# A change to a kernel

A Trainium2 kernel in raw Bass. Each change is traced through the code before it is run; then its result is given, and at the end why.

## The inputs

From the reference program:

~~~python
D_MODEL = 1024
BATCH = 1
SEQ = 512
DEPTH = 1
HG_HEADS = 8
HG_HEAD_DIM = 128
HG_WIDTH = HG_HEADS * HG_HEAD_DIM
HG_CHUNK = 64
LRU_WIDTH = D_MODEL
LRU_HEADS = 8
LRU_HEAD_DIM = LRU_WIDTH // LRU_HEADS
LRU_CONV = 4
LRU_C = 8.0
CONV_WIDTH = D_MODEL
CONV_KERNEL = 31
N_BRANCH = 3
D_FF = 2816
MIX_COLS = (4 * HG_WIDTH) + (2 * LRU_WIDTH) + (2 * CONV_WIDTH) + (N_BRANCH * D_MODEL)
_first_inputs = first_inputs
_narrow_inputs = first_inputs
GRID_W = 64
CTX_LEN = 256
A_HEADS = 8
A_HEAD_DIM = 64
D_A = A_HEADS * A_HEAD_DIM
LORA_W = 64
LORA_A = 64
LORA_G = 128
B_HEADS = 8
B_HEAD_DIM = 64
D_B = B_HEADS * B_HEAD_DIM
WIN_H = 8
WIN_W = 16
N_EXPERTS = 16
N_GROUPS = 4
EXPERTS_PER_GROUP = N_EXPERTS // N_GROUPS
TOP_K = 2
D_EXPERT = 512
RMS_EPS = 1e-6
GN_EPS = 64e-5
IN_SPLITS = (D_A, D_A, D_A, 2 * LORA_W, 2 * LORA_A, LORA_G, D_B, D_B, D_B, D_MODEL, D_MODEL)
IN_COLS = sum(IN_SPLITS)
IN_OFFSETS = tuple(int(o) for o in np.cumsum(IN_SPLITS)[:-1])
def setup_inputs(seed=0):
    out = dict(first_inputs(seed))
    for name, value in second_inputs(seed + 1).items():
        if name != "x":
            out[name + "_2"] = value
    return out
def setup_inputs(seed=0):
    import zlib
    import numpy as np
    out = dict(_drawn_inputs(seed))
    spreads = {}
    factors = {'cv_dw_b': 3.132,
     'cv_ln_g': 4.837,
     'cv_ln_b': 4.827,
     'ctx_2': 8.0,
     'c_ctx_2': 8.0,
     'mod_b_2': 8.0,
     'norm1_g_2': 8.0,
     'norm2_g_2': 37.686,
     'rw_w0_2': 43.512,
     'rw_w_lora_b_2': 64.0,
     'rw_a0_2': 64.0,
     'rw_a_lora_b_2': 64.0,
     'rw_k_k_2': 64.0,
     'rw_k_a_2': 64.0,
     'rw_r_k_2': 3.138,
     'rw_ln_g_2': 64.0,
     'rw_ln_b_2': 64.0,
     'na_q_g_2': 8.0,
     'na_k_g_2': 8.0,
     'na_rpb_2': 8.0,
     'proj_b_2': 7.306,
     'router_bias_2': 8.0}
    for name, (base, spread) in spreads.items():
        noise = np.random.default_rng([zlib.crc32(name.encode()), seed]).standard_normal(out[name].shape)
        drawn = base * np.exp(spread * noise) if base else spread * noise
        out[name] = jnp.asarray(drawn.astype(out[name].dtype))
    for name, factor in factors.items():
        out[name] = (out[name] * factor).astype(out[name].dtype)
    return out
~~~

## The kernel

This version passes the check below. Parts that the changes do not touch are left out, as marked.

~~~python
from contextlib import ExitStack
import numpy as np
import concourse.bass as bass
from concourse import mybir
ALU = mybir.AluOpType
ACT = mybir.ActivationFunctionType
AX = mybir.AxisListType
F32 = mybir.dt.float32
U32 = mybir.dt.uint32
F32R = mybir.dt.float32r
P = 128
T = 512
# ... lines 13 to 15 left out
DT = D // P
# ... lines 17 to 40 left out
PARTS = [("ffn1_in", 2 * FT), ("ffn1_out", FT), ("hq0", 3), ("hv0", 4), ("hv1", 4),
         ("hgrn", 3 * HEADS - 3), ("lru", 4 * DT), ("merge", 6 * DT),
         ("mix_out", DT), ("ffn2_in", 2 * FT), ("ffn2_out", FT), ("in2", 23), ("v2", 4),
         ("gates", 2 * DT), ("proj", DT), ("out2", DT)]
# ... lines 45 to 50 left out
SPLIT_AT = {}
_at = 0
for _n, _c in PARTS:
    if _n in ("ffn1_in", "ffn1_out", "hv0", "hq0", "hv1", "hgrn", "lru", "ffn2_in", "ffn2_out", "merge", "mix_out", "in2", "v2", "gates", "proj", "out2"):
        SPLIT_AT[_n] = _at
# ... lines 56 to 73 left out
def hybrid_block_kernel(nc, stream, par, x_t, mod_w, c_rows, vbias, gate_w, masks, ctx_t, rpb, router_w, lora, experts, spill, gates_dram, xs_dram, ys_dram, out):
    ctx = ExitStack()
    with ctx:
# ... lines 77 to 114 left out
        WHI = {"hv0": whi_h, "hq0": whi_h, "hv1": whi_h, "hgrn": whi_h, "lru": whi_h, "in2": whi2, "v2": whi2, "gates": whi2, "proj": whi3, "out2": whi3}
# ... lines 116 to 137 left out
        w_lo = sem("w_lo")
# ... lines 139 to 160 left out
        def split_lo(pool, part, j, i=0, per=0):
            s = (SLAB_AT[part] + j) % RING
            pool.wait_ge(w_hi, i * per + (SPLIT_AT[part] + j + 1))
            pool.tensor_tensor(ring_r[:, s, :, :], ring[:, s, :, :], f(WHI.get(part, whi)[:, s, :, :]), ALU.subtract).then_inc(w_lo, 1)
        def use_split(pe, part, j, i=0, per=0):
            s = (SLAB_AT[part] + j) % RING
            pe.wait_ge(w_lo, i * per + (SPLIT_AT[part] + j + 1))
# ... lines 168 to 402 left out
        def ffn_pool(pool, n):
            part = f"ffn{n + 1}_in"
            with pool.Fori(0, 3 * FT // 4) as i:
                for j in range(4):
                    split_lo(pool, part, j, i, 4)
            for j in range(3 * FT // 4 * 4, 3 * FT):
                split_lo(pool, part, j)
# ... lines 410 to 457 left out
        def hgrn_pool(pool):
# ... lines 459 to 464 left out
            for j in range(3):
                split_lo(pool, "hq0", j)
# ... lines 467 to 469 left out
            for g in range(2):
                for j in range(4):
                    split_lo(pool, f"hv{g}", j)
            for h in range(1, HEADS):
                for n in range(3):
                    split_lo(pool, *head_slab(h, n))
            for j in range(4):
                split_lo(pool, "lru", j)
# ... lines 478 to 779 left out
        def lru_pool(pool):
# ... lines 781 to 786 left out
            pool.wait_ge(w_lo, SPLIT_AT["merge"] + 4)
            for j in range(4, 6 * DT):
                split_lo(pool, "merge", j)
# ... lines 790 to 792 left out
            for j in range(DT):
                split_lo(pool, "mix_out", j)
# ... lines 795 to 894 left out
        def lru_dve(dve):
# ... lines 896 to 899 left out
            dve.wait_ge(w_lo, SPLIT_AT["lru"] + 4)
            def channels(j, last):
                own = lambda name: dve.wait_ge(s, lv.at(j, name))
                tap = lambda name, t: pv[:, bass.ds(j + (PAR_AT[name] + t * DT), 1)]
                ahead = (lambda n: split_lo(dve, "merge", n)) if last else (lambda n: split_lo(dve, "lru", 4 + n, j, 4))
# ... lines 905 to 1156 left out
        def block2_pool(pool):
# ... lines 1158 to 1162 left out
            for j in range(23):
                split_lo(pool, "in2", j)
            for j in range(4):
                split_lo(pool, "v2", j)
# ... lines 1167 to 1348 left out
        def na_pool(pool):
# ... lines 1350 to 1368 left out
            for n in range(GATES):
                split_lo(pool, "gates", n)
# ... lines 1371 to 2146 left out
        def rwkv_out_act(act):
# ... lines 2148 to 2152 left out
            act.wait_ge(xd.sem, xd.at(0, "cen"))
            act.activation(ysq, yrows, ACT.Square).then_inc(s, 1)
            act.wait_ge(xd.sem, xd.at(0, "var"))
            act.activation(gst[:, 2, :], gst[:, 1, :], ACT.Sqrt, bias=eps[:, 4:5], scale=1.0 / L).then_inc(s, 1)
            for q in range(4):
                act.wait_ge(xe.sem, xe.at(0, f"g{q}"))
                act.activation(gat[:, q, :], psum[:, q, :], ACT.Copy).then_inc(s, 1)
            for c in range(8):
                act.wait_ge(xe.sem, xe.at(0, f"t{c}"))
                act.activation(ya[:, :, c * L:(c + 1) * L], bd(psum[:, 6 + c % 2, 0:4 * L]), ACT.Copy).then_inc(s, 1)
                if c < 4:
                    act.wait_ge(xd.sem, xd.at(0, "b3"))
                    split_hi(act, "proj", c)
        def rwkv_out_dve(dve):
            s = xd.sem
            own = lambda n: dve.wait_ge(s, xd.at(0, n))
            dve.wait_ge(dve_s.sem, dve_s.end())
            dve.tensor_reduce(gst[:, 0, :], yrows, AX.X, ALU.add).then_inc(s, 1)
            own("sum")
            dve.tensor_scalar(gst[:, 0, :], gst[:, 0, :], 1.0 / L, None, ALU.mult).then_inc(s, 1)
            own("mu")
            dve.tensor_tensor(yrows, yrows, gst[:, 0, :].unsqueeze(2).to_broadcast([P, 32, L]), ALU.subtract).then_inc(s, 1)
            def weighted(q):
                dve.tensor_tensor(rk3[:, q % 2, :], Z[:, q, 0:T], Z[:, 4 + q, 0:T], ALU.mult).then_inc(s, 1)
                own(f"p{q}")
                dve.tensor_scalar(rk3[:, q % 2, :], rk3[:, q % 2, :], col("r_k", q), None, ALU.mult).then_inc(s, 1)
            def bonus(q):
                dve.wait_ge(xe.sem, xe.at(0, f"b{q}"))
                dve.tensor_tensor(bon[:, q, :], psum[:, 4 + q % 2, :], Z[:, 8 + q, 0:T], ALU.mult).then_inc(s, 1)
            weighted(0)
            weighted(1)
            dve.wait_ge(xa.sem, xa.at(0, "sq"))
            dve.tensor_reduce(gst[:, 1, :], ysq, AX.X, ALU.add).then_inc(s, 1)
            bonus(0)
            weighted(2)
            bonus(1)
            weighted(3)
            bonus(2)
            bonus(3)
            dve.wait_ge(xa.sem, xa.at(0, "std"))
            dve.reciprocal(gst[:, 3, :], gst[:, 2, :]).then_inc(s, 1)
            own("is")
            dve.wait_ge(xz, 2)
            for c in range(8):
                if c >= 2:
                    dve.wait_ge(xe.sem, xe.at(0, f"t{c - 2}"))
                for h in range(2):
                    r = slice(64 * h, 64 * h + 64)
                    dve.tensor_tensor(ybd[c % 2][r, :, 64 - 64 * h:128 - 64 * h], yacc[r, c, :, :], gst[r, 3, 4 * c:4 * c + 4].unsqueeze(2).to_broadcast([64, 4, L]),
                                      ALU.mult).then_inc(s, 1)
            split_lo(dve, "proj", 0)
            split_lo(dve, "proj", 1)
            dve.wait_ge(xa.sem, xa.at(0, "c7"))
            for q in range(4):
                dve.scalar_tensor_tensor(ya[:, q, :], ya[:, q, :], col("ln_g", q), bon[:, q, :], ALU.mult, ALU.add).then_inc(s, 1)
            split_lo(dve, "proj", 2)
            for q in range(4):
                own(f"f{q}")
                dve.scalar_tensor_tensor(ya[:, q, :], ya[:, q, :], col("ln_b", q), gat[:, q, :], ALU.add, ALU.mult).then_inc(ye.sem, 1)
        def rwkv_out_pool(pool):
            pool.wait_ge(dve_s.sem, dve_s.end())
            pool.dma_start(gate_a[:, :, :], gates_dram[:, 0::2, :]).then_inc(gates_in[0], 16)
            for n in range(2):
                pool.memset(ybd[n], 0.0).then_inc(xz, 1)
        merged2 = mem[:, 0:DT * T].rearrange("p (m t) -> p m t", t=T)
        gs = mem[:, DT * T:DT * T + 4 * T].rearrange("p (b s t) -> p b s t", b=2, s=2)
        m2d = Steps(sem("merge2_dve"), "a b s")
        reloaded = sem("reloaded")
        ybh = part_of_mem("ybh", 65 * T, [4, T])
        ybl = part_of_mem("ybl", N0, [4, T])
        yah = part_of_mem("yah", 40 * T, [4, T])
        yal = part_of_mem("yal", 15 * TA, [4, T])
        m2h = xn_r
        m2l = part_of_mem("m2l", 0, [DT, T])
        m2x_act = Steps(sem("merge2_x_hi"), "b0 b1 b2 b3 a0 a1 a2 a3")
        m2x_pool = Steps(sem("merge2_x_lo"), "b0 b1 b2 b3")
        m2y_dve = sem("merge2_y_lo")
        def merge2_pool(pool):
            for q in range(4):
                pool.wait_ge(m2x_act.sem, m2x_act.at(0, f"b{q}"))
# ... lines 2233 to 2240 stand in the diff
            pe.wait_ge(xe.sem, xe.end(1))
            pe.wait_ge(xa.sem, xa.at(0, "c7"))
            pe.wait_ge(m2x_pool.sem, m2x_pool.end(1))
            def branch(w, bank, b, high, low):
                for k in range(4):
                    ins = product(pe, psum[:, bank + b, :], w, 4 * b + k, high[:, k, :], low[:, k, :], k == 0, k == 3)
                return ins
            for m in range(4):
                branch(use_split(pe, "proj", m), 2 * m, 1, ybh, ybl)
            pe.wait_ge(m2y_dve, 4)
            for m in range(DT):
                bank = 2 * (m % 4)
                if m >= 4:
                    pe.wait_ge(m2d.sem, m2d.at(m - 4, "b"))
                w = use_split(pe, "proj", m)
                if m >= 4:
                    branch(w, bank, 1, ybh, ybl)
                branch(w, bank, 0, yah, yal).then_inc(slab_used, 1)
            pe.wait_ge(m2d.sem, m2d.end(8))
            for m in range(DT):
                w = use_split(pe, "out2", m)
                for k in range(DT):
                    if m == 0:
                        pe.wait_ge(x_lo, INPUT_AT["merged2"] + k + 1)
                    ins = product(pe, psum[:, m, :], w, k, m2h[:, k, :], m2l[:, k, :], k == 0, k == DT - 1)
                ins.then_inc(slab_used, 1)
                if m >= 2:
                    norm_sum(pe, 5, m - 2)
            norm_sum(pe, 5, DT - 2)
            norm_sum(pe, 5, DT - 1)
        def merge2_act(act):
            for q in range(4):
                act.wait_ge(ye.sem, q + 1)
                act.activation(yah[:, q, :], ya[:, q, :], ACT.Copy).then_inc(m2x_act.sem, 1)
            def high(m):
                act.wait_ge(m2d.sem, m2d.at(m, "s"))
                act.activation(m2h[:, m, :], merged2[:, m, :], ACT.Copy, scale=0.5).then_inc(x_hi, 1)
            def next_slab(j):
                if j < DT:
                    split_hi(act, "proj", j)
                else:
                    split_hi(act, "out2", j - DT)
            for m in range(DT):
                if m:
                    high(m - 1)
                next_slab(m + 4)
            high(DT - 1)
        def merge2_dve(dve):
            s = m2d.sem
            split_lo(dve, "proj", 3)
            for q in range(4):
                dve.wait_ge(m2x_act.sem, m2x_act.at(0, f"a{q}"))
                dve.tensor_tensor(yal[:, q, :], ya[:, q, :], f(yah[:, q, :]), ALU.subtract).then_inc(m2y_dve, 1)
            def low(m):
                dve.wait_ge(x_hi, INPUT_AT["merged2"] + m + 1)
                dve.scalar_tensor_tensor(m2l[:, m, :], merged2[:, m, :], 0.5, f(m2h[:, m, :]),
                                         ALU.mult, ALU.subtract).then_inc(x_lo, 1)
            for m in range(DT):
                if m == 0:
                    for b in range(2):
                        dve.wait_ge(gates_in[b], 16)
                dve.wait_ge(slab_used, SLAB_AT["proj"] + m + 1)
                if m >= 2:
                    dve.wait_ge(s, m2d.at(m - 2, "s"))
                for b, tanh in enumerate((gate_a, xn)):
                    dve.scalar_tensor_tensor(gs[:, m % 2, b, :], tanh[:, m, :], 1.0, psum[:, 2 * (m % 4) + b, :],
                                             ALU.add, ALU.mult).then_inc(s, 1)
                dve.wait_ge(s, m2d.at(m, "b"))
# ... lines 2309 to 2314 stand in the diff
                dve.wait_ge(slab_used, SLAB_AT["out2"] + m + 1)
                dve.scalar_tensor_tensor(resid[:, m, :], psum[:, m, :], modv[:, 2 * DT + m, 0:1], resid[:, m, :],
                                         ALU.mult, ALU.add).then_inc(resid_ready, 1)
                for j in FIRST_LO[m]:
                    dve.wait_ge(e_hi, j + 1)
                    dve.tensor_tensor(er_r[:, j, :], er[:, j, :], f(eh[:, j, :]), ALU.subtract).then_inc(e_lo_dve, 1)
        shared_at = lambda first, n: shared[:, first:first + n]
        rw = shared_at(0, 160)
        tri = shared_at(160, P)
        rt = [shared_at(288 + 64 * n, 64) for n in range(18)]
        oh2 = shared_at(1440, 128)
        ohx = shared_at(1568, 128)
        r16 = [shared_at(1696 + 16 * n, 16) for n in range(8)]
        cmp = shared_at(1824, 112)
        iotab = shared_at(1936, 8)
        eidf = shared_at(1944, 8)
        g8 = shared_at(1952, 8)
        s8 = shared_at(1960, 8)
        slot_i = sb("slot_i", [P, 8], U32)
        eid_i = sb("eid_i", [P, 8], U32)
        RS_ = 12
        ER0 = 21 * T
        er = part_of_mem("er", ER0, [RS_, D], F32)
        er_r = part_of_mem("er_r", ER0, [RS_, D])
        eh = part_of_mem("eh", ER0 + RS_ * D, [RS_, D])
        xt = part_of_mem("xt", 0, [4, D], F32)
        xs = part_of_mem("xs", 4 * D, [D], F32)[:, :]
        xbh = [part_of_mem(f"xbh{n}", 6 * D + 2 * n * D, [DT, P]) for n in range(2)]
        xbl = [part_of_mem(f"xbl{n}", 6 * D + (2 * n + 1) * D, [DT, P]) for n in range(2)]
        sig_t = nc.alloc_sbuf_tensor_at("sig_t", [P, T], F32, offset=place["ring"])
        hid_t = nc.alloc_sbuf_tensor_at("hid_t", [P, T], F32, offset=place["ring"] + 4 * T)
        hh = nc.alloc_sbuf_tensor_at("hh", [P, 4, P], F32R, offset=place["ring"] + 8 * T)
        hl = nc.alloc_sbuf_tensor_at("hl", [P, 4, P], F32R, offset=place["ring"] + 12 * T)
        y_t = nc.alloc_sbuf_tensor_at("y_t", [P, D], F32, offset=place["ring"] + 16 * T)
        yg = [part_of_mem("yg0", 0, [4, D], F32), xn[:, :, :].rearrange("p (t a) c -> p t (a c)", t=4)]
        router_in = sem("router_in")
        router_pe = sem("router_pe")
        logits_out = sem("router_logits")
        router_act = sem("router_act")
        rank_pe = sem("rank_pe")
        tri_ready = sem("tri_ready")
        xt_pe = sem("xt_pe")
        xt_ready = sem("xt_ready")
        scattered = sem("scattered")
        rs = Steps(sem("router_dve"), "lg den score sel hi lo top mid lo1 sec grp best eqg pick mxg ing pen mul msel "
                   + " cut ".join(f"mx{n} eq{n} w{n} pk{n} oh{n}" for n in range(2)) + " chosen cs sum inv gate "
                   + "e128 iob pos cnt o1 o2 o3 cum t16 base rel ge m1 m2 slot sm sv sx gm gv ec es em ei")
        e_in = [sem(f"e_in{r}") for r in range(RS_)]
        e_hi = sem("e_hi")
        e_lo_dve = sem("e_lo_dve")
        e_used = sem("e_used")
        xs_in = sem("xs_in")
        xT_done = sem("xT_done")
        xh_done = sem("xh_done")
        xl_done = sem("xl_done")
        sig_done = sem("sig_done")
        sg_done = sem("sg_done")
        h_done = sem("h_done")
        hT_done = sem("hT_done")
        hh_done = sem("hh_done")
        hl_done = sem("hl_done")
        y_out = sem("y_out")
        y_st = sem("y_st")
        y_in = [sem(f"y_in{t}") for t in range(4)]
        mix1 = sem("moe_mix1")
        mix2 = sem("moe_mix2")
        back_pe = sem("back_pe")
        out_ready = sem("out_ready")
        stored = sem("stored")
        LAST = NB - 1
        is_block = lambda b, n: isinstance(b, int) and b == n
        def first_slab(b):
            return b * 12 - 4
        def weight(kind, e, j):
            return experts[bass.ds(e * 12 + (j + 4 * kind), 1), :, :].rearrange("a p d -> p (a d)")
        def moe_sync(sp):
            sp.wait_ge(m2d.sem, m2d.end(8))
            for j in range(8):
                sp.dma_start(er[:, j, :], weight(j // 4, 0, j % 4)).then_inc(e_in[j], 16)
            def load(slot, src):
# ... lines 2395 to 2870 left out
def lay_out(inputs):
# ... lines 2872 to 2891 left out
    proj = np.concatenate([i["proj_a_2"][0], i["proj_b_2"][0]])
    parts.append(gates.transpose(1, 0, 2, 3, 4).reshape(-1, P, SLAB, P))
    parts.append(k_slabs(proj))
# ... lines 2895 to 2942 left out
~~~

## The check

Each version is built for the chip and then run in the instruction-level simulator with its race detector on. The run must end, and the outputs must be finite and agree with the reference within bounds. A version can fail by a data race, a semaphore race, a deadlock, NaN or inf, wrong values, a read of memory that it has not written, or a refusal by the build. The simulator fills memory that was never written with NaN and refuses most reads of bytes that still belong to an earlier tile.

## Change 1, to the kernel above

~~~diff
--- before.py
+++ after.py
@@ -2233,8 +2233,7 @@
                 pool.tensor_tensor(ybl[:, q, :], yb[:, q, :], f(ybh[:, q, :]), ALU.subtract).then_inc(m2x_pool.sem, 1)
             pool.wait_ge(ye.sem, 4)
             pool.dma_start(resid[:, :, :], spill).then_inc(reloaded, 16)
-            for j in range(4, DT):
-                split_lo(pool, "proj", j)
+            pool.wait_ge(w_lo, SPLIT_AT["proj"] + DT)
             for j in range(DT):
                 split_lo(pool, "out2", j)
         def merge2_pe(pe):
@@ -2309,6 +2308,8 @@
                 dve.tensor_tensor(merged2[:, m, :], gs[:, m % 2, 0, :], gs[:, m % 2, 1, :], ALU.add).then_inc(s, 1)
                 if m:
                     low(m - 1)
+                if m < 4:
+                    split_lo(dve, "proj", m + 4)
             low(DT - 1)
             dve.wait_ge(reloaded, 16)
             for m in range(DT):
~~~

### Trace

1. The diff has two hunks.
 - Hunk 1, `merge2_pool`: the loop `split_lo(pool, "proj", j)` for j = 4..7 goes, and `pool.wait_ge(w_lo, SPLIT_AT["proj"] + DT)` stands in its place. It touches `w_lo`, `w_hi` and ring slots.
 - Hunk 2, `merge2_dve`: after `low(m - 1)`, each m < 4 runs `split_lo(dve, "proj", m + 4)`. It touches `ring`, `ring_r`, `whi3`, `w_hi` and `w_lo`.

2. Coverage and constants. D = 1024 and P = 128, so DT = 8. m = 0,1,2,3 gives slabs 4,5,6,7. Slabs 0, 1 and 2 are split in `rwkv_out_dve` and slab 3 at the head of `merge2_dve`. Each of the eight is split once. PARTS has `("proj", DT)` directly before `out2`, so with B = SPLIT_AT["proj"], the new wait is for B+8, which is the count before out2's first increment. No index leaves the part.

3. Can another increment meet a wait on `w_lo`? The Vector queue now adds B+1..B+8 in program order. The pool stays at its wait for B+8 before adding for out2 slab 0. Without that wait the pool could add early for PE's `use_split(pe, "proj", m)`; with it, the value B+m+1 can come only from the split of slab m. The old handover from slab 3 on Vector to slab 4 on the pool is gone, and the new handover has an explicit wait. The handover from gates to proj is upstream and unchanged.

4. Does Vector wait on ScalarE while ScalarE waits on Vector? ScalarE runs `next_slab(4)` before any `high`. At Vector m = 0, slab 4 needs `w_hi` B+5, which needs no `m2d` step. At m = 1, `low(0)` needs `high(0)`, which needs step s of m = 0, already issued; `next_slab(5)` follows and serves the split of slab 5. At m = 3, `low(2)` needs `high(2)`, which needs s of m = 2, and `next_slab(7)` comes straight after. No `high(m)` is needed for the split at m: ScalarE has only `high(m-1)` in front of slab m+4. This closes.

5. Does PE wait on Vector in a circle? PE first uses slabs 0..3 for branch 1, with `w_lo` to B+4, all split before Vector's loop. It then waits `m2y_dve` 4, also produced before the loop, and runs branch 0 for m = 0..3 without any `m2d` wait. So `slab_used` rises by 4 independently. At m = 4 it waits for b of m = 0 and `w_lo` B+5; both come from Vector's trip 0. Vector at m = 4 waits for PE's use of slab 4. For PE m = 7 the needs are b of m = 3 and B+8, both from Vector's trip 3. Vector m = 7 comes later.

6. Might ring refill close a circle? The load code and RING are left out. If the ring were as small as four slots, slab 4+m would need PE's use of slab m, which Vector's trip m has already waited for through `slab_used` proj+m+1. A larger ring asks for less. No cycle appears.

7. Pool neighbours: the DMA of `spill` into `resid` is issued before the new wait, so `reloaded` reaches 16 regardless. Vector waits on it only after its loop, so the pool's wait cannot hold it up. Out2 splits begin after trip 3; ScalarE's `next_slab(8)` comes at its m = 4 after `high(3)`, needing s of m = 3, which precedes slab 7's split. PE reaches out2 later still.

8. Memory order of the new Vector access: it reads `ring` and `whi3` and writes `ring_r`. `split_lo` contains `wait_ge(w_hi, B+m+5)`, so ScalarE's high part is complete. PE's reads are behind `w_lo`, attached to the subtract itself. The pool's `ye.sem` wait, which used to stand before these splits, is not lost in effect: Vector made those `ye` increments itself, and PE has consumed their products before trip 0. A later load over the slot is behind PE's use.

9. Vector neighbours: `low` reads `merged2` and writes `m2l`, with its own waits retained; `gs` reuse keeps `m2d.at(m - 2, "s")`. The split touches neither. Per the Trainium skill's VectorE page, a same-engine read-after-write needs a semaphore; the split reads nothing Vector has just produced, since its inputs come from the load and ScalarE. SBUF operands of a subtract are legal there, as slabs 0..3 show by the same form.

10. Weighing: the riskiest new access is the split of slab 7 at trip 3, closed by `w_hi` B+8 following `high(2)`, with the handover closed by the pool's wait for B+8. No fault is met; the forecast is a pass.

Verdict before the run: it passes the check (chance of passing: 91 in 100).

### Result

The version passed the check.

## Why change 1 passed

A near version failed with a semaphore race:

~~~text
SemaphoreRace: PE (I-17517) waits for semaphore $117 w_lo >= 303, which can be met by DVE (I-22594) (incremented it to 303) and also by Pool (I-1856) (incremented it to 304): on hardware the wait may pass after either.
~~~

From that version to this one:

~~~diff
--- before.py
+++ after.py
@@ -2234,4 +2234,5 @@
             pool.wait_ge(ye.sem, 4)
             pool.dma_start(resid[:, :, :], spill).then_inc(reloaded, 16)
+            pool.wait_ge(w_lo, SPLIT_AT["proj"] + DT)
             for j in range(DT):
                 split_lo(pool, "out2", j)
~~~

The riskiest point is the handover on `w_lo`. `use_split(pe, "proj", 7)` waits for a bare count, SPLIT_AT["proj"] + 8. Summing PARTS with FT = 22 and DT = 8 puts `proj` at 295, if the left-out lines add each `_c`. That makes 303 slab 7 and 304 `out2` slab 0, matching the message.

The change gives slabs 4 to 7 to VectorE, while the pool still splits `out2`. The line that orders the two is `pool.wait_ge(w_lo, SPLIT_AT["proj"] + DT)`. The near version differs only by lacking it.

There the pool's first `out2` split waits only for its `w_hi`. ScalarE reaches `next_slab(8)` after `high(3)`, which needs step s of m = 3. VectorE issues that step before `split_lo(dve, "proj", 7)`. So the pool's increment may come before VectorE's, and PE's wait for 303 could pass with slab 7 of `ring_r` unsplit. The message names this pair: DVE to 303, Pool to 304.

The rule, taken from the message, is that a wait must not be satisfiable by either of two unordered increments. With the wait, the pool adds nothing until all eight `proj` increments have landed. In the kernel before the change the pool split `proj` 4 to 7 itself, so its own queue kept the order.

The trace in hindsight. The forecast was right. Step 3 decided it: "Without that wait the pool could add early", which the near version's message confirms.

Step 8 is false in "PE has consumed their products before trip 0". The wait `slab_used` at proj + 1 stands inside trip 0 and confirms only slab 0's use; PE still reads `yah` and `yal` for later slabs. The splits need no `ye` data, so nothing breaks.

Step 6 and the refill claim in step 8 rest on left-out load lines, and step 2's count on the left-out `_at` update. The pass settles the deadlock doubts of steps 4 to 6 in the simulator. A chip run is not run.

To carry over. When slab splits that increment a shared counter move to another engine, check that the engine adding the next counts does so only after the last moved count has landed or after the wait for that count has passed, since a wait on its own inputs need not order the two.
